# A change to a kernel

A Trainium2 kernel in raw Bass. Each change is traced through the code before it is run; then its result is given, and at the end why.

## The inputs

From the reference program:

~~~python
D_MODEL = 1024
BATCH = 1
SEQ = 128
DEPTH = 4
DEC_BATCH = 1
DEC_SEQ = 512
PAST_LEN = 128
GRID_W = 64
N_MIXERS = 3
N_HEADS = 16
N_KV_HEADS = 4
HEAD_DIM = D_MODEL // N_HEADS
Q_PER_KV = N_HEADS // N_KV_HEADS
QKV_DIM = (N_HEADS + 2 * N_KV_HEADS) * HEAD_DIM
WINDOW = 128
BLOCK = 128
ROPE_THETA = 10000.0
POOL_WINDOWS = (2, 4, 8, 16)
N_POOL_GROUPS = 4
POOL_GROUP_DIM = D_MODEL // N_POOL_GROUPS
N_FFT_GROUPS = 4
FFT_GROUP_DIM = D_MODEL // N_FFT_GROUPS
D_FF = ((8 * D_MODEL // 3 + 127) // 128) * 128
CONV_W = 3
EPS = 1e-6
NEG_INF = -1e30
N_ATTN_LAYERS = (DEPTH + 2) // 3
N_POOL_LAYERS = (DEPTH + 1) // 3
N_FFT_LAYERS = DEPTH // 3
kernel_name = 'hybrid_diffusion_prefix_trunk_step'
_drawn_inputs = setup_inputs
def setup_inputs(seed: int = 0) -> dict:
    key = jax.random.key(seed)
    ks = jax.random.split(key, 24)
    def nrm(k, shape, scale=1.0):
        return jax.random.normal(k, shape, jnp.float32) * scale
    cache_shape = (DEC_BATCH, N_ATTN_LAYERS, PAST_LEN, N_KV_HEADS, HEAD_DIM)
    return {
        'x_prompt': nrm(ks[0], (BATCH, SEQ, D_MODEL)),
        'x_sample': nrm(ks[1], (DEC_BATCH, DEC_SEQ, D_MODEL)),
        'cache_k': nrm(ks[2], cache_shape),
        'cache_v': nrm(ks[3], cache_shape),
        'c': nrm(ks[4], (DEC_BATCH, D_MODEL)),
        'c_ctx': nrm(ks[5], (D_MODEL,)),
        'norm_mix': 1.0 + nrm(ks[6], (DEPTH, D_MODEL), 0.1),
        'norm_ffn': 1.0 + nrm(ks[7], (DEPTH, D_MODEL), 0.1),
        'ada_w': nrm(ks[8], (DEPTH, D_MODEL, 6 * D_MODEL), 0.5 * D_MODEL ** -0.5),
        'ada_b': nrm(ks[9], (DEPTH, 6 * D_MODEL), 0.02),
        'attn_w_qkv': nrm(ks[10], (N_ATTN_LAYERS, D_MODEL, QKV_DIM), D_MODEL ** -0.5),
        'attn_q_norm': 1.0 + nrm(ks[11], (N_ATTN_LAYERS, HEAD_DIM), 0.1),
        'attn_k_norm': 1.0 + nrm(ks[12], (N_ATTN_LAYERS, HEAD_DIM), 0.1),
        'attn_sink': nrm(ks[13], (N_ATTN_LAYERS, N_HEADS)),
        'attn_w_o': nrm(ks[14], (N_ATTN_LAYERS, N_HEADS * HEAD_DIM, D_MODEL), (N_HEADS * HEAD_DIM) ** -0.5),
        'pool_w': nrm(ks[15], (N_POOL_LAYERS, N_POOL_GROUPS, POOL_GROUP_DIM, POOL_GROUP_DIM), POOL_GROUP_DIM ** -0.5),
        'pool_scale': 1.0 + nrm(ks[16], (N_POOL_LAYERS, D_MODEL), 0.1),
        'fnet_w': nrm(ks[17], (N_FFT_LAYERS, D_MODEL, D_MODEL), D_MODEL ** -0.5),
        'ffn_w_in': nrm(ks[18], (DEPTH, D_MODEL, 2 * D_FF), D_MODEL ** -0.5),
        'ffn_conv_w': nrm(ks[19], (DEPTH, CONV_W, 2 * D_FF), CONV_W ** -0.5),
        'ffn_conv_b': nrm(ks[20], (DEPTH, 2 * D_FF), 0.02),
        'ffn_w_out': nrm(ks[21], (DEPTH, D_FF, D_MODEL), D_FF ** -0.5),
    }
def setup_inputs(seed=0):
    import zlib
    import numpy as np
    out = dict(_drawn_inputs(seed))
    spreads = {}
    factors = {'cache_k': 3.174, 'attn_q_norm': 8.0, 'attn_sink': 8.0, 'ffn_conv_b': 5.079}
    for name, (base, spread) in spreads.items():
        noise = np.random.default_rng([zlib.crc32(name.encode()), seed]).standard_normal(out[name].shape)
        drawn = base * np.exp(spread * noise) if base else spread * noise
        out[name] = __import__('jax').numpy.asarray(drawn.astype(out[name].dtype))
    for name, factor in factors.items():
        out[name] = (out[name] * factor).astype(out[name].dtype)
    return out
~~~

## The kernel

This version passes the check below. Parts that the changes do not touch are left out, as marked.

~~~python
from contextlib import ExitStack
import numpy as np
import concourse.bass as bass
from concourse import mybir
F32 = mybir.dt.float32
F32R = mybir.dt.float32r
ALU = mybir.AluOpType
ACT = mybir.ActivationFunctionType
P = 128
D = 1024
KT = D // P
LAT, CTX = 512, 128
# ... lines 13 to 16 left out
DEPTH = 4
KINDS = ("attn", "pool", "fnet", "attn")
# ... lines 19 to 21 left out
FT = FF // P
HALF = FT // 2
AW = 256
NCH = 6 * D // AW
CT = AW // P
# ... lines 27 to 30 left out
POOL_SPAN = [(max(P * b - REACH, 0), min(P * (b + 1) + REACH, LAT)) for b in range(LAT // P)]
POOL_AT = (0, P + REACH, P + REACH, 2 * P + 3 * REACH, 3 * P + 4 * REACH)
POOL_COLS = 4 * P + 4 * REACH
MIX_UNITS = {"attn": 20, "pool": 0, "fnet": 8}
# ... lines 35 to 40 stand in the diff
SHIFTS = slice(MAIN, CTX0)
UNIT0 = [sum(MIX_UNITS[k] + FFN_UNITS for k in KINDS[:i]) for i in range(DEPTH + 1)]
SQ0 = [sum(2 * KT + (10 if k == "attn" else 0) for k in KINDS[:i]) for i in range(DEPTH)]
RMS0 = [sum(2 + (2 if k == "attn" else 0) for k in KINDS[:i]) for i in range(DEPTH)]
HFREE0 = [(KT - 1) * sum(k != "pool" for k in KINDS[:i]) for i in range(DEPTH)]
# ... lines 46 to 48 left out
        self.eng, self.sem, self.n, self.off = eng, sem, 0, 0
# ... lines 50 to 58 left out
def build(nc, t):
    with ExitStack() as ctx:
        def sb(name, shape, dt=F32, stack=None):
            return (stack or ctx).enter_context(nc.sbuf_tensor(name, shape, dt))
        def sem(name):
            return ctx.enter_context(nc.semaphore(name))
        x = sb("x", [P, KT, NT])
        h = sb("h", [P, KT, 2, NT], F32R)
        h_hi, h_lo = h[:, :, 0, :], h[:, :, 1, :]
        w_raw = [sb(f"w_raw{s}", [P, HALF, P]) for s in range(2)]
        w_hi = [sb(f"w_hi{s}", [P, HALF, P], F32R) for s in range(2)]
# ... lines 70 to 75 stand in the diff
        gains = sb("gains", [P, DEPTH, 2, KT, 2])
        gain_now = sb("gain_now", [P, KT, 2])
        pool_scale = sb("pool_scale", [P, KT, 2])
        pool_gate = sb("pool_gate", [P, KT, 2])
        conv = sb("conv", [P, DEPTH * 2 * FT, 4])
# ... lines 81 to 148 left out
        ps = ctx.enter_context(nc.psum_tensor("ps", [P, 8, 512], F32))
        INV_LAT, INV_CTX = 4, 5
        SUMS = slice(256, 266)
        ADA_APART = ps[:, 6, 0:AW], ps[:, 7, 0:CT * ROW_COLS]
# ... lines 153 to 184 left out
        xn_made = sem("xn_made")
        hh_made = sem("hh_made")
        hl_made = sem("hl_made")
        cond_made = sem("cond_made")
# ... lines 189 to 194 stand in the diff
        ada_done = sem("ada_done")
        conv_done = sem("conv_done")
        silu_made = sem("silu_made")
        prod_made = sem("prod_made")
# ... lines 199 to 214 left out
        pool_done = sem("pool_done")
# ... lines 216 to 239 left out
        def z_product(s):
            return ps[:].rearrange("p b n -> p (b n)")[:, (4 + 2 * s) * 512:(4 + 2 * s) * 512 + 5 * P]
        units = []
        for layer, kind in enumerate(KINDS):
            if kind == "attn":
# ... lines 245 to 247 left out
            elif kind == "fnet":
                units += [(KT, t["w_fnet"], n) for n in range(KT)]
            for half in range(2):
                units += [(KT, t["w_in"], (2 * layer + half) * 2 * HALF + n) for n in range(2 * HALF)]
                units += [(HALF, t["w_out"], (2 * layer + half) * KT + n) for n in range(KT)]
        assert len(units) == UNIT0[DEPTH]
        COND_CONSTS = ((cond_act, "cond"), (pick, "pick"), (ada_bias, "ada_bias"), (gains, "gains"))
# ... lines 255 to 257 left out
        JOINED = ((LAT0, CTX0 - LAT0, 0), (CTX0, CTX, 1))
        N_SETUP = 6
        STAGE_IN = (5, 5, 5, 10)
        TOKEN_BLOCKS = [LAT0 + P * n for n in range(LAT // P)] + [CTX0]
# ... lines 262 to 267 stand in the diff
            c = FIRST_CHUNKS + w // 2 - 1
            return c if layer == 0 and w % 2 == 0 and FIRST_CHUNKS <= c < NCH else None
        def out_bank(layer, w):
            return ps[:, 6 + (w % 2 if layer else 0), 0:P]
        block = ctx.enter_context(nc.Block())
        @block.sync
        def _(sp):
            def load_unit(u, par, k, src):
                if not isinstance(u, int) or u >= 2:
                    sp.wait_ge(lo_made, u - 1)
                sp.dma_start(w_raw[par][:, 0:k, :], src).then_inc(raw_in[par], 16)
            def load_units(u0, n):
                for u in range(u0, u0 + n):
                    k, arr, row = units[u]
                    load_unit(u, u % 2, k, arr[row].rearrange("p (k c) -> p k c", k=k))
            def load_chunk(c, par, src):
# ... lines 284 to 289 stand in the diff
                return arr[bass.ds(row, 1)].rearrange("a p (k c) -> p (a k) c", k=k)
            def load_first(p):
                sp.dma_start(first_w[p - 2][:], chunk_rows(first_chunk(p))).then_inc(first_in[p - 2], 16)
            for dst, src in COND_CONSTS:
                sp.dma_start(dst[:], t[src]).then_inc(cond_in, 16)
            sp.dma_start(x[:], t["x"]).then_inc(x_in, 16)
            for p in range(2):
                load_chunk(p, p, chunk_rows(first_chunk(p)))
            for dst, src in CONSTS:
                sp.dma_start(dst[:], t[src]).then_inc(const_in, 16)
            load_units(0, 2)
# ... lines 301 to 306 stand in the diff
                if layer and kind != "pool":
                    load_units(u0, 2)
                    sp.wait_ge(unit_done, u0)
                a = layer // 3
                if kind == "attn":
                    for dst, src in ((rope_cos[:], t["rope_cos"]), (rope_sin[:], t["rope_sin"]),
                                     (band[:], t["band"]), (ck[:], t["cache_k"][a]), (cv[:], t["cache_v"][a])):
                        sp.dma_start(dst, src).then_inc(stage_in, 16)
                elif kind == "fnet":
                    sp.dma_start(tab_raw[:, 0:6, :], t["dft"][4:10].rearrange("k p c -> p k c")).then_inc(tab_in[1], 16)
                    sp.dma_start(ctx_tab[:], t["dft_ctx"]).then_inc(ctx_tab_in, 16)
                for n in range(MIX_UNITS[kind]):
                    if n >= 2:
                        load_units(u0 + n, 1)
                    if layer == 0 and n in (2, 3):
                        load_chunk(FIRST_CHUNKS + n - 2, n % 2, chunk_rows(FIRST_CHUNKS + n - 2))
                    if kind == "attn" and n == 13:
                        sp.wait_ge(qk_ready, 10 * (a + 1))
                        sp.wait_ge(qkv_out, 12 * (a + 1))
                        sp.dma_start(t["new_k"][a], qkv[:, K0:K0 + 2, CTX0:CTX0 + CTX]).then_inc(out_sent, 16)
                        sp.dma_start(t["new_v"][a], qkv[:, V0:V0 + 2, CTX0:CTX0 + CTX]).then_inc(out_sent, 16)
                        if layer == 0:
                            for c in range(FIRST_CHUNKS + 2, NCH):
                                load_chunk(c, c % 2, chunk_rows(c))
                if layer + 1 < DEPTH and KINDS[layer + 1] == "pool":
                    sp.wait_ge(o_done, 40 * (a + 1))
                    sp.dma_start(pool_tab[:], t["pool_tab"]).then_inc(pool_in, 16)
                for half in range(2):
                    ub = u0 + MIX_UNITS[kind] + half * (2 * HALF + KT)
                    up_row = (2 * layer + half) * 2 * HALF
                    if half and layer + 1 < DEPTH and KINDS[layer + 1] == "fnet":
                        sp.wait_ge(pool_done, KT)
# ... lines 339 to 362 stand in the diff
                sp.dma_start(t["y"][:, o, :], x[:, o, :]).then_inc(out_sent, 16)
            sp.wait_ge(out_sent, 16 * (4 + KT))
        @block.gpsimd
        def _(pool):
            pool.memset(ones[:], 1.0).then_inc(setup_done, 1)
            pool.memset(eps[:], EPS).then_inc(setup_done, 1)
            pool.memset(eps_wide[:], EPS * HD).then_inc(setup_done, 1)
# ... lines 370 to 375 stand in the diff
            for layer in range(DEPTH):
                for second in (False, True):
                    m = 2 * layer + second
                    for kk in range(1, KT):
# ... lines 380 to 382 left out
                        pool.tensor_tensor(sq_sum[:], sq_sum[:], sq[kk % 2][:], ALU.add).then_inc(sq_added, 1)
                    if KINDS[layer] == "attn" and not second:
# ... lines 385 to 389 left out
                        for w in range(w0, w0 + 40):
# ... lines 391 to 398 left out
                            pool.tensor_tensor(prob[w % 3][:, :, end:end + 1].rearrange("p h c -> p (h c)"),
                                               sink[:, a, head:head + 5:4], q_rms[:, tile, nb, :],
                                               ALU.mult).then_inc(sink_put, 1)
        @block.tensor
        def _(pe):
# ... lines 404 to 453 left out
            def block_sums(src, sel, cols):
                for tb in range(5):
                    at = TOKEN_BLOCKS[tb]
                    c0 = SUMS.start + 2 * tb
                    mm = pe.matmul(ps[:, INV_CTX, c0:c0 + cols], src[:, at:at + P], sel, start=True, stop=True)
                return mm
            def turn_back(r, cols=1):
                pe.wait_ge(inv_made, r + 1)
                for tb in range(5):
                    out = ps[:, INV_LAT, tb * P:(tb + 1) * P] if tb < 4 else ps[:, INV_CTX, 0:P]
                    src = inv_rms[:, tb, 0:1].broadcast_to((P, P)) if cols == 1 else inv_wide[:, tb, :]
# ... lines 465 to 485 left out
            def chunk_turn(c):
                return c // 2 if c < 2 else c // 2 - (FIRST_CHUNKS - 2) // 2
            def ada_multiply(batch, b, par, turn, out=ADA_APART):
                if batch < FIRST_PAIRS and batch:
                    weights = first_w[2 * batch + b - 2]
                    pe.wait_ge(first_in[2 * batch + b - 2], 16)
                else:
                    weights = ada_w[par]
                    pe.wait_ge(ada_in[par], turn * 16 + 16)
                first = isinstance(b, int) and b == 0
                if first and batch:
                    pe.wait_ge(ada_row, batch)
                    pe.wait_ge(ada_done, batch)
                for r in range(2):
                    for j in range(4):
                        mm = pe.matmul(out[0][32 * j:32 * j + 32, :],
                                       cond_act[:, 4 * r + j, bass.ds(b * 2, ROW_COLS)],
                                       weights[:, 4 * r + j, :], start=(first and r == 0), stop=(r == 1),
                                       skip_group_check=True)
                mm.then_inc(ada_mm, 1)
            def ada_turn(batch, out=ADA_APART):
                pe.wait_ge(ada_row, batch + 1)
# ... lines 508 to 528 left out
            for layer, kind in enumerate(KINDS):
# ... lines 530 to 533 left out
                if kind == "attn":
# ... lines 535 to 574 left out
                    def turn(w):
# ... lines 576 to 619 left out
                elif kind == "pool":
# ... lines 621 to 634 left out
                    def pooling(n):
# ... lines 636 to 647 left out
                        mm.then_inc(pool_done, 1)
# ... lines 649 to 653 left out
                else:
                    pe.wait_ge(tabl_made, 2)
                    for g in range(4):
# ... lines 657 to 678 left out
                        for c in range(2):
                            if g:
                                pe.wait_ge(ftl_made, 6 * (g - 1) + 4 + c + 1)
                            for tb in range(4):
                                for part in range(2):
                                    col = part * 256 + c * P
                                    for n, (ab, tab) in enumerate(((ab_hi, tab_hi), (ab_hi, tab_lo),
                                                                   (ab_lo, tab_hi))):
                                        pe.matmul(ps[:, 2 * c, :], ab[:, tb, col:col + P],
# ... lines 688 to 690 left out
                            for part in range(2):
                                col = part * 256 + c * P
                                mm = pe.matmul(ps[:, 2 * c + 1, 0:CTX], ab_ctx[:, col:col + P],
# ... lines 694 to 696 left out
                    pe.wait_ge(ftl_made, 24)
                    for n in range(KT):
                        unit(u0 + n, n % 2, KT, h_tiles, None, (u0 + n) // 2, frees=(n == KT - 1),
                             plain=(n == KT - 1))
# ... lines 701 to 707 stand in the diff
                    else:
                        unit(ub, 0, KT, h_tiles, None, ub // 2)
                        unit(ub + 1, 1, KT, h_tiles, None, ub // 2)
                    batch = FIRST_PAIRS + 1 + 2 * layer + half
                    if not last:
                        ada_multiply(batch, 0, 0, chunk_turn(c0))
                    if last:
                        with pe.Fori(0, HALF // 2) as i:
                            for n in range(4):
                                u = ub + 2 + n
                                unit(i * 4 + u, n % 2, KT, h_tiles, None, i * 2 + u // 2)
# ... lines 719 to 729 stand in the diff
                    if not last:
                        ada_turn(batch)
                    unit(ub + 2 * HALF + 1, 1, HALF, f_tiles, None, (ub + 2 * HALF) // 2)
                    with pe.Fori(0, KT // 2 - 2) as i:
                        for n in range(2):
                            u = i * 2 + (ub + 2 * HALF + 2 + n)
                            unit(u, n, HALF, f_tiles, None, i + (ub + 2 * HALF + 2) // 2)
                    for n in range(KT - 2, KT):
                        u = ub + 2 * HALF + n
                        unit(u, n % 2, HALF, f_tiles, None, u // 2, plain=(half and n == KT - 1))
        @block.scalar
        def _(act):
            def split_hi(u, par, k, turn):
                if not isinstance(u, int) or u >= 2:
                    act.wait_ge(unit_done, u - 1)
                act.wait_ge(raw_in[par], turn * 16 + 16)
                act.activation(w_hi[par][:, 0:k, :], w_raw[par][:, 0:k, :], ACT.Copy).then_inc(hi_made, 1)
            def tail_copy(u, par):
                act.wait_ge(unit_done, u + 1)
                act.activation(tail_low[par][:], ps[:, 2 * par + 1, TAIL:2 * TAIL], ACT.Copy).then_inc(tail_copied, 1)
            def no_tail(u):
                wait_taken(act, u - 1)
                act.sem_inc(tail_copied, 1)
# ... lines 753 to 770 left out
            def square(kk, src):
                dst = sq_sum if kk == 0 else sq[kk % 2]
                act.activation(dst[:], src, ACT.Square).then_inc(sq_made, 1)
# ... lines 774 to 782 left out
            def root(i, done, used, scale, cols):
# ... lines 784 to 786 left out
                act.activation(rms[:, :, 0:cols],
                               ps[:, INV_CTX, SUMS].rearrange("p (b c) -> p b c", c=2)[:, :, 0:cols], ACT.Sqrt,
                               bias=eps[:, 0:1], scale=scale).then_inc(rms_made, 1)
            def query_root(a, tile):
                act.wait_ge(heads_summed, 10 * a + tile + 3)
                act.activation(q_rms[:, tile, :, :],
                               ps[:, INV_CTX, SUMS].rearrange("p (b c) -> p b c", c=2), ACT.Sqrt,
                               bias=eps_wide[:, 0:1], scale=1.0).then_inc(q_root, 1)
            def gained(layer, second, tiles):
                m = 2 * layer + second
                shift = 24 if second else 0
                for kk in tiles:
                    if m == 0:
                        act.wait_ge(gain_made, kk // 2 + 1)
                    elif kk == 0:
                        act.wait_ge(gain_made, m + FIRST_PAIRS)
# ... lines 803 to 808 left out
                    for at, n, cnd in STREAMS:
                        op = act.activation(h_hi[:, kk, at:at + n], x[:, kk, at:at + n], ACT.Identity,
                                            scale=gain_now[:, kk, cnd:cnd + 1])
# ... lines 812 to 818 left out
            def shifted(layer, tiles):
                md = mods[layer % 2]
                for kk in tiles:
                    act.wait_ge(xn_made, KT * (layer - 1) + kk + 1)
                    for at, n, cnd in STREAMS:
                        dst = h_whole if KINDS[layer] == "pool" else h_hi
                        op = act.activation(dst[:, kk, at:at + n], xn[kk % 2][:, at:at + n], ACT.Identity,
                                            bias=md[:, kk, cnd:cnd + 1])
# ... lines 827 to 833 left out
            act.activation(cond_act[:], cond_act[:], ACT.Silu).then_inc(cond_made, 1)
# ... lines 835 to 845 left out
            for layer, kind in enumerate(KINDS):
                u0 = UNIT0[layer]
                norm(layer, False, KT if layer == 0 else 0 if explicit(layer, False) else KT - 1)
                if kind == "attn":
                    a = layer // 3
                    for n in range(12):
# ... lines 852 to 862 left out
                        for at, nn, cnd in JOINED:
                            src, bias = scaled[n % 2][:, at:at + nn], scaled[n % 2][:, SHIFT_AT[cnd]:SHIFT_AT[cnd] + 1]
# ... lines 865 to 872 left out
                    def exps(w):
# ... lines 874 to 877 left out
                        for hd in range(2):
                            st = stat[:, w % 2, hd, :]
                            act.wait_ge(max_made, 2 * w + hd + 1)
                            act.activation(prob[w % 3][:, hd, lo:hi + 1], prob[w % 3][:, hd, lo:hi + 1], ACT.Exp,
                                           bias=st[:, 1:2], scale=q_scale[:, tile, nb, hd:hd + 1],
                                           accum_out=st[:, 2:3]).then_inc(exp_made, 1)
# ... lines 884 to 904 left out
                if kind == "pool":
                    shifted(layer, range(4))
                    for g in range(4):
                        for n in (2 * g, 2 * g + 1):
                            act.wait_ge(z_done, n + 1)
                            if g:
                                act.wait_ge(pool_done, n - 1)
# ... lines 912 to 919 left out
                if kind == "fnet":
# ... lines 921 to 923 left out
                    for g in range(4):
                        for tb in range(5):
                            act.wait_ge(ft_mm, 7 * g + tb + 1)
                            act.activation(ab_hi[:, tb, :] if tb < 4 else ab_ctx[:], ps[:, 4 + tb % 4, :],
                                           ACT.Copy).then_inc(fth_made, 1)
                        for c in range(2):
                            act.wait_ge(ft_mm, 7 * g + 5 + c + 1)
                            act.activation(h_hi[:, 2 * g + c, LAT0:LAT0 + LAT], ps[:, 2 * c, :], ACT.Copy)
                            act.activation(h_hi[:, 2 * g + c, CTX0:CTX0 + CTX], ps[:, 2 * c + 1, 0:CTX],
# ... lines 933 to 935 left out
                if kind != "pool":
                    ul = u0 + MIX_UNITS[kind] - KT
# ... lines 938 to 946 left out
                    square_tile(layer, True, KT - 1)
                    gained(layer, True, (KT - 2, KT - 1))
                    split_hi(ul + KT + 1, 1, KT, (ul + KT) // 2)
# ... lines 950 to 955 stand in the diff
                    split_hi(u + 2, par, k_next, half_u + 1)
                    act.wait_ge(taken[par], half_u + 1)
                    act.wait_ge(conv_done, v + 1)
                    act.wait_ge(prod_made, pair + 1)
                    for at, n, cnd in STREAMS:
                        op = act.activation(u_pad[par][:, at + 1:at + 1 + n], scaled[par][:, at:at + n],
                                            ACT.Identity, bias=scaled[par][:, SHIFT_AT[cnd]:SHIFT_AT[cnd] + 1])
# ... lines 963 to 965 left out
                    act.activation(conv_out[par][:], u_pad[par][:, 1:NT + 1], ACT.Identity,
                                   bias=conv[:, v, 3:4] if isint else conv[:, bass.ds(v, 1), 3],
                                   scale=conv[:, v, 1:2] if isint else conv[:, bass.ds(v, 1), 1]
                                   ).then_inc(conv_init, 1)
                    if par == 0:
                        act.wait_ge(conv_done, v + 3)
                        act.activation(gate_act[:], conv_out[0][:], ACT.Silu).then_inc(silu_made, 1)
                for half in range(2):
                    ub = u0 + MIX_UNITS[kind] + half * (2 * HALF + KT)
                    v0 = (2 * layer + half) * 2 * HALF
                    with act.Fori(0, HALF // 2) as i:
                        for n in range(4):
                            up_step(i * 4 + (ub + n), n % 2, i * 2 + (ub + n) // 2,
                                    i * 2 + (v0 + n) // 2, i * 4 + (v0 + n), KT)
                    for n in range(2 * HALF - 2, 2 * HALF):
                        up_step(ub + n, n % 2, (ub + n) // 2, (v0 + n) // 2, v0 + n, HALF)
# ... lines 982 to 1006 left out
                if layer + 1 < DEPTH and KINDS[layer + 1] == "fnet":
# ... lines 1008 to 1010 left out
        def _(dve):
# ... lines 1012 to 1019 left out
            def ada_copy(batch, end, out=ADA_APART):
                dve.wait_ge(ada_mm, end)
                if batch:
                    dve.wait_ge(ada_col, batch)
                dve.tensor_copy(ada_rows[:], out[0]).then_inc(ada_row, 1)
            def ada_add(batch, layer, c0, n_chunks, out=ADA_APART):
                dve.wait_ge(ada_col, batch + 1)
                cols = out[1].rearrange("p (n b c) -> p b n c", n=CT, c=2)[:, 0:n_chunks, :, :]
                tiles = slice(CT * c0, CT * (c0 + n_chunks))
# ... lines 1029 to 1034 stand in the diff
                    dve.wait_ge(inv_turned, r)
                if cols == 1:
                    dve.reciprocal(inv_rms[:, :, 0:1], rms[:, :, 0:1]).then_inc(inv_made, 1)
                    return
                own.link(dve.reciprocal(inv_rms[:, :, 0:cols], rms[:, :, 0:cols]))
                dve.tensor_copy(inv_wide[:].rearrange("p b (c n) -> p b c n", c=cols),
                                inv_rms[:, :, 0:cols].unsqueeze(3).broadcast_to((P, 5, cols, P // cols))
                                ).then_inc(inv_made, 1)
            def gain(layer, second):
# ... lines 1044 to 1049 stand in the diff
                dve.wait_ge(gain_made, m + FIRST_PAIRS)
                if KINDS[layer] == "pool" and not second:
                    own.link(dve.tensor_tensor(pool_gate[:], md[:, 16:16 + KT, :], pool_scale[:], ALU.mult))
            def first_mods(j):
                dve.wait_ge(ada_col, j + 1)
                cols = ADA_APART[1].rearrange("p (n b c) -> p b n c", n=CT, c=2)[:, 0:2, :, :]
                now = slice(CT * j, CT * j + CT)
                groups = mods[0][:, 0:2 * KT, :].rearrange("p (g n) c -> p g n c", g=2)[:, :, now, :]
                bias = ada_bias[:, 0, 0:2 * KT, :].rearrange("p (g n) c -> p g n c", g=2)[:, :, now, :]
                dve.tensor_tensor(groups, cols, bias, ALU.add).then_inc(ada_done, 1)
                dve.wait_ge(ada_done, j + 1)
                dve.scalar_tensor_tensor(gain_now[:, now, :], mods[0][:, KT + CT * j:KT + CT * j + CT, :], 1.0,
                                         gains[:, 0, 0, now, :], ALU.add, ALU.mult).then_inc(gain_made, 1)
                dve.wait_ge(gain_made, j + 1)
            def gained_low(layer, second, tiles):
                m = 2 * layer + second
                shift = 24 if second else 0
                for kk in tiles:
                    dve.wait_ge(hh_made, KT * m + kk + 1)
                    dve.tensor_tensor(h_lo[:, kk, SHIFTS], mods[layer % 2][:, shift + kk, :],
                                      h_hi[:, kk, SHIFTS].bitcast(F32), ALU.subtract)
                    for at, n, cnd in STREAMS:
                        op = dve.scalar_tensor_tensor(h_lo[:, kk, at:at + n], x[:, kk, at:at + n],
                                                      gain_now[:, kk, cnd:cnd + 1],
                                                      h_hi[:, kk, at:at + n].bitcast(F32),
                                                      ALU.mult, ALU.subtract)
                    op.then_inc(hl_made, 1)
            def norm(layer, second, first=0):
# ... lines 1078 to 1087 left out
                dve.tensor_copy(rstd[:, CTX0:CTX0 + CTX], ps[:, INV_CTX, 0:CTX]).then_inc(rstd_made, 1)
# ... lines 1089 to 1101 left out
            def normed_tiles(layer, tiles):
                base, md = KT * 2 * layer, mods[layer % 2]
                for kk in tiles:
                    if kk >= 2:
                        if KINDS[layer] == "pool":
                            dve.wait_ge(hh_made, base + kk - 1)
# ... lines 1108 to 1116 left out
                for kk in tiles:
                    dve.wait_ge(hh_made, base + kk + 1)
# ... lines 1119 to 1124 left out
            def add_tails(u, par):
                dve.wait_ge(tail_copied, u + 1)
                dve.tensor_tensor(tail[par][:], ps[:, 2 * par + 1, 0:TAIL], tail_low[par][:],
                                  ALU.add).then_inc(tail_added, 1)
                dve.wait_ge(tail_added, u + 1)
            def rescale(u, par):
# ... lines 1131 to 1133 left out
                dve.tensor_tensor(scaled[par][:, MAIN:NT], tail[par][:], rstd[:, MAIN:NT],
                                  ALU.mult).then_inc(taken[par], 1)
            def update(u, par, o, gate, plain=False):
                dve.wait_ge(unit_done, u + 1)
                end = ps[:, 2 * par + 1, 0:TAIL] if plain else tail[par][:]
                for at, n, src, cnd in ((LAT0, LAT, ps[:, 2 * par, :], 0), (CTX0, CTX, end[:, CTX0 - MAIN:TAIL], 1)):
                    if cnd:
                        if plain:
                            dve.sem_inc(tail_added, 1)
# ... lines 1143 to 1164 left out
            for layer, kind in enumerate(KINDS):
# ... lines 1166 to 1180 left out
                if kind == "attn":
# ... lines 1182 to 1196 left out
                    def turn_pairs(lat):
# ... lines 1198 to 1200 left out
                        dve.tensor_tensor(lat, lat, swapped[:], ALU.add).then_inc(qk_ready, 1)
                    def query_tables():
                        dve.wait_ge(qk_ready, 10 * a + 2)
                        dve.tensor_scalar(rope_cos[:], rope_cos[:], head_gain[:, a, 0:1], None, ALU.mult)
                        dve.tensor_scalar(rope_sin[:], rope_sin[:], head_gain[:, a, 2:3], None,
                                          ALU.mult).then_inc(rope_made, 1)
                        dve.wait_ge(rope_made, a + 1)
                    def query(tile):
# ... lines 1209 to 1215 left out
                        dve.tensor_scalar(neg_scale[:, tile, :, :], q_scale[:, tile, :, :], -1.0, None,
                                          ALU.mult).then_inc(q_scaled, 1)
                        turn_pairs(qkv[:, n, LAT0:LAT0 + LAT])
                    for n in range(12):
# ... lines 1220 to 1223 left out
                        if n in (6, 9):
# ... lines 1225 to 1228 left out
                            dve.tensor_copy(v_tok[:, 4, v * P:(v + 1) * P], ps[:, 7, 0:P]).then_inc(v_ready, 1)
# ... lines 1230 to 1238 left out
                    def masked(w):
# ... lines 1240 to 1245 left out
                        for hd in range(2):
                            dve.wait_ge(s_done, 2 * w + hd + 1)
                            st = stat[:, w % 2, hd, :]
                            own.link(dve.tensor_tensor_reduce(
                                out=prob[w % 3][:, hd, lo:hi], in0=ps[:, 2 * (w % 2) + hd, lo:hi],
                                in1=band[:, lo:hi], scale=1.0, scalar=-3e38, op0=ALU.add, op1=ALU.max,
                                accum_out=st[:, 0:1]))
# ... lines 1253 to 1255 left out
                            dve.tensor_scalar(st[:, 1:2], st[:, 0:1], neg_scale[:, tile, nb, hd:hd + 1],
                                              neg_sink[:, a, head:head + 1],
                                              ALU.mult, ALU.min).then_inc(max_made, 1)
                    def normed(w):
# ... lines 1260 to 1265 left out
                        for hd in range(2):
                            dve.tensor_scalar(prob[w % 3][:, hd, lo:hi], prob[w % 3][:, hd, lo:hi],
                                              st[:, hd, 5:6], None, ALU.mult).then_inc(p_ready, 1)
# ... lines 1269 to 1287 left out
                    if layer == 0:
                        dve.wait_ge(ada_done, FIRST_PAIRS + 1)
                    mixed(u0 + 12, layer, gate)
                else:
# ... lines 1292 to 1307 left out
                    else:
                        for g in range(4):
# ... lines 1310 to 1316 left out
                            for n in (2 * g, 2 * g + 1):
                                dve.wait_ge(pool_done, n + 1)
# ... lines 1319 to 1324 left out
                norm(layer, True, KT - 2 if kind == "pool" else KT)
                gate = mods[layer % 2][:, 40:40 + KT, :]
                last = layer + 1 == DEPTH
                if kind == "attn":
                    dve.wait_ge(out_sent, 32 * (layer // 3 + 1))
                def up_step(u, par, v, pair, tile, k_next, batch=None):
                    isint = isinstance(v, int)
                    cw = (lambda n: conv[:, v, n:n + 1]) if isint else (lambda n: conv[:, bass.ds(v, 1), n])
# ... lines 1333 to 1335 left out
                    own.link(dve.scalar_tensor_tensor(conv_out[par][:], u_pad[par][:, 0:NT], cw(0),
                                                      conv_out[par][:], ALU.mult, ALU.add))
                    dve.scalar_tensor_tensor(conv_out[par][:], u_pad[par][:, 2:NT + 2], cw(2), conv_out[par][:],
                                             ALU.mult, ALU.add).then_inc(conv_done, 1)
                    if par == 1:
# ... lines 1341 to 1343 left out
                        dve.tensor_tensor(prod[:], gate_act[:], conv_out[1][:], ALU.mult).then_inc(prod_made, 1)
                        dve.wait_ge(prod_made, pair + 2)
                        if isint:
                            fh, fl = f_hi[:, tile, :], f_lo[:, tile, :]
                        else:
                            fh, fl = (ff[:, bass.ds(tile, 1), :].rearrange("p a n -> p (a n)") for ff in (f_hi, f_lo))
# ... lines 1350 to 1356 stand in the diff
                    batch = FIRST_PAIRS + 1 + 2 * layer + half
                    with dve.Fori(0, HALF // 2) as i:
                        own.enter(i, 6)
# ... lines 1360 to 1378 stand in the diff
                            gain(layer + 1, False)
                        if early:
                            gained_low(layer + 1, False, range(3) if n == KT - 2 else range(3, KT - 1))
                        update(ud + n, n % 2, n, gate, half and n == KT - 1)
                        split_next(ud + n)
def shape_constants():
# ... lines 1385 to 1397 left out
    for g, w in enumerate(WINDOWS):
        for n, blocks in ((LAT, (0, 1, 3)), (CTX, (4,))):
            src, dst = np.arange(n)[:, None], np.arange(n)[None]
            first, end = np.clip(dst - w // 2, 0, n), np.clip(dst + w - w // 2, 0, n)
            mean = np.where((src >= first) & (src < end), (1.0 / (end - first)).astype(f), f(0)) - (src == dst)
# ... lines 1403 to 1425 left out
def lay_out(i):
# ... lines 1427 to 1431 left out
    def unit_rows(w, k):
        lead = w.shape[:-2]
        n = w.shape[-1] // P
        w = w.reshape(lead + (k, P, n, P))
        w = np.moveaxis(w, (-2, -3), (len(lead), len(lead) + 1))
        return w.reshape(-1, P, k * P)
    def column(v):
        v = v.reshape(v.shape[:-1] + (-1, P))
# ... lines 1440 to 1443 left out
    cond[:, :, ROW_COLS - 2] = i["c"][0].reshape(KT, P).T
    cond[:, :, ROW_COLS - 1] = i["c_ctx"].reshape(KT, P).T
    heads = [8 * (tl // 4) + 4 * hd + tl % 4 for tl in range(KT) for hd in range(2)]
    qcols = np.concatenate([np.arange(HD * h, HD * h + HD) for h in heads])
    cols = np.concatenate([np.arange(D + 256, D + 512), np.arange(D, D + 256), qcols])
    pairs = [n for j in range(FT) for n in (j, FT + j)]
    w_in = unit_rows(i["ffn_w_in"], KT).reshape(DEPTH, 2 * FT, P, KT * P)[:, pairs].reshape(-1, P, KT * P)
    conv = np.concatenate([i["ffn_conv_w"], i["ffn_conv_b"][:, None]], 1)
    conv = column(conv)[:, :, :, pairs].transpose(0, 1, 3, 2).reshape(P, DEPTH * 2 * FT, 4)
    partner = np.arange(P) // 32 * 32 + (np.arange(P) + 16) % 32
    q_gain = np.tile(i["attn_q_norm"], (1, 2))
    head_gain = np.stack([q_gain, np.tile(i["attn_k_norm"], (1, 2)), q_gain[:, partner]], -1)
    ck = i["cache_k"][0].reshape(2, P, 2, P).transpose(0, 3, 2, 1)
# ... lines 1457 to 1462 stand in the diff
        "pool_scale": twice(column(i["pool_scale"])[:, 0]),
        "w_qkv": unit_rows(i["attn_w_qkv"][:, :, cols], KT),
        "w_o": unit_rows(i["attn_w_o"][:, qcols], KT),
        "w_pool": unit_rows(i["pool_w"][0], 2).transpose(1, 0, 2).reshape(P, KT, 2 * P),
        "w_fnet": unit_rows(i["fnet_w"], KT),
        "w_in": w_in,
        "w_out": unit_rows(i["ffn_w_out"].reshape(DEPTH, 2, HALF * P, D), HALF),
        "conv": conv,
        "head_gain": head_gain.transpose(1, 0, 2),
        "sink": np.broadcast_to(i["attn_sink"], (P, 2, NHEADS)),
        "cache_k": ck,
        "cache_v": i["cache_v"][0].reshape(2, P, 256),
    }
    return out
def kernel(**inputs):
# ... lines 1478 to 1483 left out
    t = {k[3:]: nc.dram_tensor(k, v.shape, F32, kind="ExternalInput").ap() for k, v in arrays.items()}
    for name, shape in (("y", (P, KT, NT)), ("new_k", (2, P, 2, CTX)), ("new_v", (2, P, 2, CTX))):
        t[name] = nc.dram_tensor(f"out_{name}", shape, F32, kind="ExternalOutput").ap()
# ... lines 1487 to 1492 left out
~~~

## The check

Each version is built for the chip and then run in the instruction-level simulator with its race detector on. The run must end, and the outputs must be finite and agree with the reference within bounds. A version can fail by a data race, a semaphore race, a deadlock, NaN or inf, wrong values, a read of memory that it has not written, or a refusal by the build. The simulator fills memory that was never written with NaN and refuses most reads of bytes that still belong to an earlier tile.

## Change 1, to the kernel above

~~~diff
--- before.py
+++ after.py
@@ -35,6 +35,9 @@
 FFN_UNITS = 2 * (2 * HALF + KT)
 FIRST_CHUNKS = 2 * D // AW
 FIRST_PAIRS = FIRST_CHUNKS // 2
+PE_CHUNKS = 6
+ROW_TILES = NCH - CT * PE_CHUNKS
+UP_ROWS = ROW_TILES // 2
 COND_COLS = 62
 ROW_COLS = 32
 SHIFT_AT = (MAIN, MAIN + 1)
@@ -70,6 +73,9 @@
         w_lo = [sb(f"w_lo{s}", [P, HALF, P], F32R) for s in range(2)]
         ada_w = [sb(f"ada_w{s}", [P, KT, AW]) for s in range(2)]
         ada_rows = sb("ada_rows", [P, AW])
+        cond_wide = sb("cond_wide", [P, 2, D])
+        row_w = sb("row_w", [P, D])
+        dots = sb("dots", [P, 2])
         cond_act = sb("cond_act", [P, KT, COND_COLS])
         mods = [sb(f"mods{s}", [P, 48, 2]) for s in range(2)]
         ada_bias = sb("ada_bias", [P, DEPTH, 48, 2])
@@ -189,6 +195,12 @@
         ada_in = [sem(f"ada_in{s}") for s in range(2)]
         first_in = [sem(f"first_in{c}") for c in range(2, FIRST_CHUNKS)]
         cond_in = sem("cond_in")
+        wide_in = sem("wide_in")
+        wide_made = sem("wide_made")
+        row_in = sem("row_in")
+        down_row_in = [sem(f"down_row_in{s}") for s in range(2)]
+        row_used = sem("row_used")
+        row_put = sem("row_put")
         ada_mm = sem("ada_mm")
         ada_row = sem("ada_row")
         ada_col = sem("ada_col")
@@ -262,6 +274,12 @@
         KEYS = ((128, 384), (0, 384), (0, 384), (0, 256), (128, 256))
         BLOCKS = ((1, 2, 3), (0, 1, 2, 3), (0, 1, 2, 3), (0, 1, 3), (1,))
         WORK = [(nb, tile) for nb in range(5) for tile in range(KT)]
+        def chunks_in(layer, half):
+            return NCH + PE_CHUNKS * (2 * layer + half)
+        def rows_in(layer, half):
+            return ROW_TILES * (2 * layer + half)
+        def down_row(s):
+            return ada_w[s][:].rearrange("p k c -> p (k c)")[:, 0:D]
         def first_chunk(p):
             return p // 2 + p % 2 * FIRST_PAIRS
         def chunk_of_work(layer, w):
@@ -284,6 +302,15 @@
                 if not isinstance(c, int) or c >= 2:
                     sp.wait_ge(ada_mm, c - 1)
                 sp.dma_start(ada_w[par][:], src).then_inc(ada_in[par], 16)
+            def row_of(k, layer, half):
+                row = k + (48 * layer + 24 * half + CT * PE_CHUNKS)
+                return t["ada_t"][row] if isinstance(row, int) else t["ada_t"][bass.ds(row, 1)].rearrange("a p k -> p (a k)")
+            def load_up_row(k, layer, half):
+                sp.wait_ge(row_used, k + (rows_in(layer, half) + 1))
+                sp.dma_start(row_w[:], row_of(k, layer, half)).then_inc(row_in, 16)
+            def load_down_row(j, layer, half):
+                sp.wait_ge(row_used, rows_in(layer, half) + UP_ROWS + max(j - 1, 0) + 1)
+                sp.dma_start(down_row(j % 2), row_of(UP_ROWS + j, layer, half)).then_inc(down_row_in[j % 2], 16)
             def chunk_rows(c):
                 return t["ada_w"][c].rearrange("p (k c) -> p k c", k=KT)
             def looped(arr, k, row):
@@ -301,6 +328,7 @@
             for p in range(2, FIRST_CHUNKS):
                 load_first(p)
             sp.dma_start(conv[:], t["conv"]).then_inc(conv_in, 16)
+            sp.dma_start(cond_wide[:], t["cond_wide"]).then_inc(wide_in, 16)
             sp.wait_ge(ada_mm, FIRST_CHUNKS)
             for layer, kind in enumerate(KINDS):
                 u0 = UNIT0[layer]
@@ -339,24 +367,41 @@
                         sp.dma_start(tab_raw[:, 6:10, :],
                                      t["dft"][0:4].rearrange("k p c -> p k c")).then_inc(tab_in[0], 16)
                     c0 = NCH * (layer + 1) + half * NCH // 2
-                    with sp.Fori(0, HALF // 2) as i:
+                    more = layer + 1 < DEPTH
+                    q0 = chunks_in(layer, half)
+                    with_chunks = PE_CHUNKS // 2 if more else 0
+                    def load_up(i, base, n):
+                        load_unit(i * 4 + (ub + base + n), n % 2, KT,
+                                  looped(t["w_in"], KT, i * 4 + (up_row + base + n)))
+                    if more:
+                        with sp.Fori(0, with_chunks) as i:
+                            for n in range(4):
+                                load_up(i, 0, n)
+                                if n == 0:
+                                    load_up_row(i, layer, half)
+                                if n % 2:
+                                    if rows_in(layer, half):
+                                        sp.wait_ge(row_used, rows_in(layer, half) + 1)
+                                    if kind == "pool":
+                                        sp.wait_ge(pool_done, KT)
+                                    load_chunk(i * 2 + (q0 + n // 2), n // 2,
+                                               looped(t["ada_w"], KT, i * 2 + (c0 + n // 2)))
+                    with sp.Fori(0, HALF // 2 - with_chunks) as i:
                         for n in range(4):
-                            load_unit(i * 4 + (ub + n), n % 2, KT, looped(t["w_in"], KT, i * 4 + (up_row + n)))
-                            if n % 2 and layer + 1 < DEPTH:
-                                if kind == "pool":
-                                    sp.wait_ge(pool_done, KT)
-                                c = i * 2 + (c0 + n // 2)
-                                load_chunk(c, n // 2, looped(t["ada_w"], KT, c))
+                            load_up(i, 4 * with_chunks, n)
+                            if more and n == 0:
+                                load_up_row(i + with_chunks, layer, half)
                     load_units(ub + 2 * HALF - 2, 2)
-                    if layer + 1 < DEPTH:
-                        for c in range(c0 + HALF - 1, c0 + HALF + 1):
-                            load_chunk(c, c % 2, chunk_rows(c))
-                    with sp.Fori(0, KT // 2) as i:
-                        for n in range(2):
-                            load_unit(i * 2 + (ub + 2 * HALF + n), n, HALF,
-                                      looped(t["w_out"], HALF, i * 2 + ((2 * layer + half) * KT + n)))
+                    if more:
+                        load_up_row(UP_ROWS - 1, layer, half)
+                        sp.wait_ge(ada_mm, q0 + PE_CHUNKS)
+                    for n in range(KT):
+                        load_units(ub + 2 * HALF + n, 1)
+                        if more and n >= 2:
+                            load_down_row(n - 2, layer, half)
                     if half and layer + 1 < DEPTH and KINDS[layer + 1] == "pool":
-                        sp.wait_ge(ada_mm, NCH * (layer + 2))
+                        sp.wait_ge(ada_mm, chunks_in(layer + 1, 0))
+                        sp.wait_ge(row_used, rows_in(layer + 1, 0) + 1)
                         sp.dma_start(ada_w[0][:], t["w_pool"]).then_inc(w_pool_in, 16)
             for o in range(KT):
                 wait_taken(sp, UNIT0[DEPTH] - KT + o)
@@ -370,6 +415,8 @@
             pool.sem_inc(conv_done, 2)
             pool.sem_inc(prod_made, 1)
             pool.sem_inc(fl_made, 1)
+            pool.sem_inc(row_used, 1)
+            pool.sem_inc(row_put, 1)
             for s in range(2):
                 pool.memset(u_pad[s][:], 0.0).then_inc(setup_done, 1)
             pool.memset(rstd[:], 1.0).then_inc(setup_done, 1)
@@ -701,7 +748,7 @@
                 last = layer + 1 == DEPTH
                 for half in range(2):
                     ub = u0 + MIX_UNITS[kind] + half * (2 * HALF + KT)
-                    c0 = NCH * (layer + 1) + half * NCH // 2
+                    c0 = chunks_in(layer, half)
                     fl0 = (2 * layer + half) * HALF
                     if half == 0:
                         first_units(ub, layer, True)
@@ -719,11 +766,9 @@
                     else:
                         for n in range(2, 2 * HALF):
                             unit(ub + n, n % 2, KT, h_tiles, None, (ub + n) // 2)
-                            if n % 2 and n < 2 * HALF - 1:
+                            if n % 2 and n // 2 < PE_CHUNKS:
                                 b = n // 2
                                 ada_multiply(batch, b, b % 2, chunk_turn(c0 + b))
-                        ada_multiply(batch, HALF - 1, (HALF - 1) % 2, chunk_turn(c0 + HALF - 1))
-                        ada_multiply(batch, HALF, HALF % 2, chunk_turn(c0 + HALF))
                     def gated(kk):
                         pe.wait_ge(fl_made, fl0 + kk + 2)
                     unit(ub + 2 * HALF, 0, HALF, f_tiles, gated, (ub + 2 * HALF) // 2)
@@ -950,6 +995,8 @@
                     norm(layer, True, KT)
                 if layer == 0:
                     act.wait_ge(conv_in, 16)
+                    act.wait_ge(wide_in, 16)
+                    act.activation(cond_wide[:], cond_wide[:], ACT.Silu).then_inc(wide_made, 1)
                 def up_step(u, par, half_u, pair, v, k_next):
                     isint = isinstance(v, int)
                     tail_copy(u, par)
@@ -1029,6 +1076,30 @@
                 dve.tensor_tensor(mods[layer % 2][:, tiles, :].rearrange("p (b n) c -> p b n c", n=CT), cols,
                                   ada_bias[:, layer, tiles, :].rearrange("p (b n) c -> p b n c", n=CT),
                                   ALU.add).then_inc(ada_done, 1)
+            def up_dots(k, layer, half):
+                dve.wait_ge(wide_made, 1)
+                dve.wait_ge(row_in, k * 16 + (UP_ROWS * (2 * layer + half) * 16 + 16))
+                ada_dots(k, row_w[:], layer, half)
+            def down_dots(j, par, turn, layer, half):
+                dve.wait_ge(down_row_in[par], turn * 16 + (UP_ROWS // 2 * (2 * layer + half) * 16 + 16))
+                ada_dots(j + UP_ROWS, down_row(par), layer, half)
+            def ada_dots(k, row, layer, half):
+                r = k + rows_in(layer, half)
+                tile = k + (24 * half + CT * PE_CHUNKS)
+                dve.wait_ge(row_put, r + 1)
+                dve.tensor_tensor_reduce(
+                    out=ps[:, INV_LAT:INV_CTX + 1, :].rearrange("p b n -> p (b n)"), in0=row,
+                    in1=cond_wide[:, 0, :], scale=1.0, scalar=0.0, op0=ALU.mult, op1=ALU.add, accum_out=dots[:, 0:1])
+                dve.tensor_tensor_reduce(
+                    out=row, in0=row, in1=cond_wide[:, 1, :], scale=1.0, scalar=0.0,
+                    op0=ALU.mult, op1=ALU.add, accum_out=dots[:, 1:2]).then_inc(row_used, 1)
+                dve.wait_ge(row_used, r + 2)
+                if isinstance(tile, int):
+                    dst, bias = mods[(layer + 1) % 2][:, tile, :], ada_bias[:, layer + 1, tile, :]
+                else:
+                    dst, bias = (a.rearrange("p a c -> p (a c)") for a in (
+                        mods[(layer + 1) % 2][:, bass.ds(tile, 1), :], ada_bias[:, layer + 1, bass.ds(tile, 1), :]))
+                dve.tensor_tensor(dst, dots[:], bias, ALU.add).then_inc(row_put, 1)
             def invert(r, cols):
                 dve.wait_ge(rms_made, r + 1)
                 if r:
@@ -1044,6 +1115,8 @@
                 m = 2 * layer + second
                 md = mods[layer % 2]
                 dve.wait_ge(ada_done, FIRST_PAIRS + (1 if layer == 0 else 2 * layer + second))
+                if layer:
+                    dve.wait_ge(row_put, rows_in(layer - 1, second) + ROW_TILES + 1)
                 sc = 32 if second else 8
                 dve.scalar_tensor_tensor(gain_now[:], md[:, sc:sc + KT, :], 1.0,
                                          gains[:, layer, int(second), :, :], ALU.add, ALU.mult).then_inc(gain_made, 1)
@@ -1350,7 +1423,7 @@
                         own.link(dve.tensor_scalar(fh, prod[:], 1.0, None, ALU.mult))
                         dve.tensor_tensor(fl, prod[:], fh.bitcast(F32), ALU.subtract).then_inc(fl_made, 1)
                         if batch is not None:
-                            ada_copy(batch, (batch - FIRST_PAIRS + 1) * (NCH // 2) + NCH // 2)
+                            ada_copy(batch, (batch - FIRST_PAIRS) * PE_CHUNKS + NCH)
                 for half in range(2):
                     ub = u0 + MIX_UNITS[kind] + half * (2 * HALF + KT)
                     v0 = (2 * layer + half) * 2 * HALF
@@ -1360,19 +1433,27 @@
                         for n in range(4):
                             up_step(i * 4 + (ub + n), n % 2, i * 4 + (v0 + n), i * 2 + (v0 + n) // 2,
                                     i * 2 + n // 2, KT)
+                            if n == 0 and not last:
+                                up_dots(i, layer, half)
                     own.leave(HALF // 2)
                     for n in range(2 * HALF - 2, 2 * HALF):
                         up_step(ub + n, n % 2, v0 + n, (v0 + n) // 2, n // 2, HALF, None if last else batch)
+                        if n == 2 * HALF - 2 and not last:
+                            up_dots(UP_ROWS - 1, layer, half)
                     ud = ub + 2 * HALF
                     for n in range(2):
                         update(ud + n, n, n, gate)
                         split_next(ud + n)
                         if n == 0 and not last:
-                            ada_add(batch, layer + 1, half * NCH // 2, NCH // 2)
+                            ada_add(batch, layer + 1, half * NCH // 2, PE_CHUNKS)
+                        if not last:
+                            down_dots(n, n, 0, layer, half)
                     with dve.Fori(0, KT // 2 - 2) as i:
                         for n in range(2):
                             update(i * 2 + (ud + 2 + n), n, i * 2 + (2 + n), gate)
                             split_lo(i * 2 + (ud + 4 + n), n, HALF)
+                            if not last:
+                                down_dots(i * 2 + (2 + n), n, i + 1, layer, half)
                     early = half and not last and not explicit(layer + 1, False)
                     for n in range(KT - 2, KT):
                         if early and n == KT - 2:
@@ -1457,6 +1538,8 @@
     out = {
         "x": token_columns(i["x_sample"][0], i["x_prompt"][0]),
         "cond": cond,
+        "cond_wide": np.broadcast_to(np.stack([i["c"][0], i["c_ctx"]]), (P, 2, D)),
+        "ada_t": i["ada_w"][1:].transpose(0, 2, 1).reshape(-1, P, D),
         "ada_w": i["ada_w"].reshape(DEPTH, KT, P, NCH, AW).transpose(0, 3, 2, 1, 4).reshape(-1, P, KT * AW),
         "ada_bias": twice(column(i["ada_b"])),
         "gains": twice(np.stack([column(i["norm_mix"]), column(i["norm_ffn"])], 2)),
~~~

### Trace

1. The hunks in order.
 - Constants: PE_CHUNKS = 6. With NCH = 24 and CT = 2, ROW_TILES = 12 and UP_ROWS = 6.
 - SBUF: `cond_wide` (8 KiB a partition), `row_w` (4 KiB), `dots` (8 B).
 - Semaphores: wide_in, wide_made, row_in, down_row_in[2], row_used, row_put.
 - Helpers: `chunks_in`, `rows_in`, `down_row` (an alias of the start of `ada_w[s]`).
 - SP: row loaders; the cond_wide load; the up loop split in two; the down loop unrolled; the w_pool wait changed.
 - Pool: one seed increment each for row_used and row_put.
 - PE: six chunks per half, base c0 = chunks_in.
 - ACT: Silu of cond_wide in place.
 - DVE: dot products (banks 4 and 5 as scratch output), a row_put wait in gain, a new ada_copy count, calls in the up and down phases.
 - Host: `cond_wide` and `ada_t`.

2. Sizes: D_FF = 2816, FT = 22, HALF = 11. The chunks give tiles 0..11 of a half. Rows give `tile = k + (24 * half + 12)`, which is 12..23 or 36..47. Together they cover 48 tiles over two halves. Up rows: five loop trips plus UP_ROWS-1 make k = 0..5. Down rows: n = 0, 1, then two trips of two, so j = 0..5 and k = 6..11. Twelve in all, none missing.

3. Is the host row the right one? `ada_w[1:].transpose(0,2,1).reshape(-1,P,D)` has 48 blocks per layer, so row 48*layer + 24*half + 12 + k is layer+1's tile, with the contraction along the free axis. `cond_wide` holds c, then c_ctx, matching dots columns 0 and 1 and the mods column order. Both operands are [P,1024], and `ps[:, 4:6, :]` flattened is also [P,1024].

4. Chunk counts. PE: b = 0 after the first two units, then odd n = 3..11 gives b = 1..5. `chunk_turn(24)` = 12-3 = 9. Parity 0 has received chunk 0 and then 8, 10, ..., 22, nine loads before chunk 24, so turn 9 waits for 160: right. c0 stays even, so `b % 2` is the parity. ada_copy for batch 5 waits 1*6+24 = 30 = chunks_in(0,0)+6; for batch 10 it waits 60, also right. ada_add takes six groups, 12 tiles.

5. SP chunk loads: trips i = 0..2 load q0+2i at n = 1 and q0+2i+1 at n = 3. The wait for ada_mm c-1 covers chunk c-2, the previous owner of that buffer. PE does that chunk after unit 4i-3 (or 4i-1), while SP has already loaded 4i+1 (or 4i+3). No cycle there. The second Fori has two trips with base 12, units 12..19; the last two units are separate.

6. Up row buffer. `load_up_row` waits row_used >= k + rows_in + 1. With the Pool seed of 1, that means k rows of this half are used. First trip: 1, met by Pool only, since DVE cannot increment before its row arrives. Middle k = 3 in layer 0: 4. Last k = 5: 6. row_in waits k*16 + 6*(2*layer+half)*16 + 16, one load in flight at a time.
 Can row and weights starve each other? SP loads unit 4i, then waits for up_dots(i-1), which follows unit 4(i-1) on DVE. That step needs unit 4i-2 at most, loaded earlier. For k = 5 SP waits for up_dots(4), after unit 16. Then it waits for ada_mm q0+6, reached after unit 11. It closes.

7. Down rows. j = 0, 1 wait row_used rows_in+7, all six up rows. j = 2 waits rows_in+8, so down row 0 is used; j = 5 waits rows_in+11, down rows 0..3. That is the earlier row of the same parity. Loads: down row 0 follows unit n = 2, which DVE needs at `split_next(ud)` before down_dots(0). Row 2 follows unit 4 and waits for down_dots(0). Row 5 follows unit 7 and waits for down_dots(3), whose split_lo needs unit 5, already loaded. DVE waits turn*16 + 3*(2*layer+half)*16 + 16 per parity, with j = 4 at turn 2: three loads per half. No cycle.

8. Can a down row overwrite live chunk weights, or a later chunk a live row? Before the down loop: `sp.wait_ge(ada_mm, q0 + PE_CHUNKS)`. Before the next half's chunks: `row_used` at rows_in+1, all previous rows. Before w_pool: ada_mm 36 and row_used 25, which are layer 0's 36 chunks and 24 rows plus the seed. The chunks of the pool layer still wait pool_done, which also stands before its down rows. Each overwrite is covered.

9. Banks 4 and 5 are shared with the norm. Before: DVE's norm(layer, True) copies rstd from them ahead of up_step, so PE's turn and ACT's root are over. During the FFN, units write banks 2*par and 2*par+1, i.e. 0..3, and the ada work uses 6 and 7. After: the next block_sums need squares of the final x tiles, from `update(ud + n, ...)` for n = 6, 7, which follow every down_dots on DVE. Some norm lines are left out, but this data dependence is visible. The write is fp32, and the Trainium skill's PSUM page permits VectorE 4-byte writes. Both inputs are in SBUF, starting at partition 0.

10. The DVE hazards inside ada_dots. The first reduction reads row, and the second reads it too and overwrites it in place, with no wait between them. `dve.wait_ge(row_used, r + 2)` is seed plus r+1 rows, so the second has completed before dots is read. The first precedes it on what the skill's PSUM page calls a strict FIFO queue, and there is an instruction between it and the reader. `row_put` at r+1 holds the next overwrite of dots. None of the new DVE functions changes the `own` count, which remains six per trip.

11. Readers of the new mods tiles: gain(layer+1, False) waits rows_in(layer,0)+13, all of half 0; second waits rows_in(layer,1)+13. Both gates and the scales are thereby complete, in DVE order. The ACT shifts use tiles 0..7 and 24..31, still made by chunks. The destination mods belong to the preceding layer, whose norm, gate and shift reads are over before this FFN's dots.

12. cond_wide is loaded, waited for, passed through Silu, and wide_made is awaited by up_dots; down_dots follow. Every row operand is DMA-written before its read. Scratch needs no prior contents. The seeds of row_used and row_put are each consumed before DVE's first increment, so no wait mixes them.

13. The SBUF growth is about 12 KiB; the total cannot be formed because allocations are left out. The riskiest new access is the alias of row loads onto `ada_w`, closed by the ada_mm and row_used waits; the PSUM scratch is next. The forecast is a pass, with the unseen space total and the hidden norm lines as residual risk.

Verdict before the run: it passes the check (chance of passing: 83 in 100).

### Result

The version passed the check.

## Why change 1 passed

A near version deadlocked:

~~~text
DeadlockException: Deadlock detected!
simulate(): machine quiescent with 9 timeline(s) still parked — deadlock:
  Core 0: SP waits for DVE, DVE waits for ACT, ACT waits for SP.
  The program has branches, so an instruction said to be still to come may never run.
  Core 0: SP is stuck at I-303 (DMACopy, kernel.py:307): row_used (Sem148) is 7 and must be >= 8. DVE I-26652 (ISA, kernel.py:1078) would add 1, but comes 6 instructions after I-21560, where DVE is stuck; 33 more instructions would add to it.
[cut]
~~~

From that version to this one (the hunks that bear on the fault; 7 others are left out):

~~~diff
--- before.py
+++ after.py
@@ -300,10 +303,13 @@
                     sp.wait_ge(ada_mm, c - 1)
                 sp.dma_start(ada_w[par][:], src).then_inc(ada_in[par], 16)
-            def load_row(k, layer, half):
-                r = k + rows_in(layer, half)
-                sp.wait_ge(row_used, r + 1)
+            def row_of(k, layer, half):
                 row = k + (48 * layer + 24 * half + CT * PE_CHUNKS)
-                src = t["ada_t"][row] if isinstance(row, int) else t["ada_t"][bass.ds(row, 1)].rearrange("a p k -> p (a k)")
-                sp.dma_start(row_w[:], src).then_inc(row_in, 16)
+                return t["ada_t"][row] if isinstance(row, int) else t["ada_t"][bass.ds(row, 1)].rearrange("a p k -> p (a k)")
+            def load_up_row(k, layer, half):
+                sp.wait_ge(row_used, k + (rows_in(layer, half) + 1))
+                sp.dma_start(row_w[:], row_of(k, layer, half)).then_inc(row_in, 16)
+            def load_down_row(j, layer, half):
+                sp.wait_ge(row_used, rows_in(layer, half) + UP_ROWS + max(j - 1, 0) + 1)
+                sp.dma_start(down_row(j % 2), row_of(UP_ROWS + j, layer, half)).then_inc(down_row_in[j % 2], 16)
             def chunk_rows(c):
                 return t["ada_w"][c].rearrange("p (k c) -> p k c", k=KT)
@@ -383,14 +391,16 @@
                             load_up(i, 4 * with_chunks, n)
                             if more and n == 0:
-                                load_row(i + with_chunks, layer, half)
+                                load_up_row(i + with_chunks, layer, half)
                     load_units(ub + 2 * HALF - 2, 2)
                     if more:
-                        load_row(UP_ROWS - 1, layer, half)
+                        load_up_row(UP_ROWS - 1, layer, half)
+                        sp.wait_ge(ada_mm, q0 + PE_CHUNKS)
                     for n in range(KT):
                         load_units(ub + 2 * HALF + n, 1)
-                        if more and n < ROW_TILES - UP_ROWS:
-                            load_row(UP_ROWS + n, layer, half)
+                        if more and n >= 2:
+                            load_down_row(n - 2, layer, half)
                     if half and layer + 1 < DEPTH and KINDS[layer + 1] == "pool":
                         sp.wait_ge(ada_mm, chunks_in(layer + 1, 0))
+                        sp.wait_ge(row_used, rows_in(layer + 1, 0) + 1)
                         sp.dma_start(ada_w[0][:], t["w_pool"]).then_inc(w_pool_in, 16)
             for o in range(KT):
~~~

The fragile place is SP's down loop. It interleaves weight loads, which DVE needs in order to advance, with row loads that wait for DVE.

In the near version `load_row(UP_ROWS + n, ...)` followed each unit n at once, into the single `row_w`. For n = 1 its wait was `r + 1` = 7 + 1 = 8, in layer 0, half 0. The message shows that value: `row_used` is 7 and must be >= 8. Seven is the seed plus six up rows, so DVE had still to use down row 0. That use follows `split_next(ud)`, whose ACT partner likely needs weight unit ud+2. SP loads that unit only after the blocked row. The message gives the same ring: SP waits for DVE, DVE for ACT, ACT for SP. The part shown does not name the ACT instruction.

Here `if more and n >= 2` with `load_down_row(n - 2, ...)` puts row j behind unit j+2. The wait `UP_ROWS + max(j - 1, 0) + 1` asks only for row j-2. Rows 0 and 1 need 7. Row 2 needs 8, after unit 4; row 5 needs 11, after unit 7. Each awaited use needs a unit already issued.

The rule, from the code and the message: SP issues in order, so no load may stand behind a wait whose satisfaction needs that load.

On a chip. No chip run of this version is shown, and a pass in the simulator leaves that open.

The trace in hindsight. Step 7 decided it: it put down row 0 behind unit 2 and ran row 2's wait back to down_dots(0), the edge on which the near version locked. Recounts agree: waits 7, 7, 8, 9, 10 and 11 for j = 0..5, three loads per parity and half, ada_mm 36 and row_used 25 before w_pool, 160 for chunk 24. Step 7's link from `split_next(ud)` to unit 2 rests on an unprinted body; the near message supports it. Step 9 rested partly on left-out norm lines and step 13 on an unformed space total; the pass settles both for the checker.

To carry over. When loads that wait for a consumer are threaded into an in-order queue that also feeds that consumer, write down for each such wait which later load on the same queue the consumer needs first. Where the use of row r needs unit r+2, a load that waits for that use must stand behind unit r+2.
